# A change to a kernel

A Trainium2 kernel in raw Bass. Each change is traced through the code before it is run; then its result is given, and at the end why.

## The inputs

From the reference program:

~~~python
D_MODEL = 1024
BATCH = 1
SEQ = 256
DEPTH = 1
CHUNK = 64
EPS = 1e-6
D_CONV = D_MODEL
CONV_K = 31
SSM_EXPAND = 2
D_INNER = SSM_EXPAND * D_MODEL
SSM_HEADDIM = 64
SSM_HEADS = D_INNER // SSM_HEADDIM
SSM_GROUPS = 4
SSM_HPG = SSM_HEADS // SSM_GROUPS
SSM_STATE = 128
SSM_CONV_K = 4
N_BRANCHES = 2
IN_GLU = 2 * D_CONV
IN_Z = D_INNER
IN_XBC = D_INNER + 2 * SSM_GROUPS * SSM_STATE
IN_DT = SSM_HEADS
IN_GATE = N_BRANCHES * D_MODEL
D_IN_PROJ = IN_GLU + IN_Z + IN_XBC + IN_DT + IN_GATE
MOE_GROUPS = 8
MOE_EXPERTS_PER_GROUP = 8
N_EXPERTS = MOE_GROUPS * MOE_EXPERTS_PER_GROUP
MOE_TOP_K = 2
D_FF_EXPERT = D_MODEL // 2
MOE_BLOCK = 128
DEPTH_2 = 2
MLA_HEADS = 8
MLA_NOPE = 64
MLA_ROPE = 32
MLA_QK = MLA_NOPE + MLA_ROPE
MLA_V = 64
MLA_Q_RANK = 384
MLA_KV_RANK = 256
ROPE_BASE = 10000.0
Q_BLOCK = 128
GLA_HEADS = 4
GLA_DK = 64
GLA_DV = 128
GLA_GATE_RANK = 16
GLA_TAU = 16.0
GLA_CHUNK = 64
S5_CH = 512
S5_GROUP = 16
S5_GROUPS = S5_CH // S5_GROUP
S5_STATE = 64
def setup_inputs(seed=0):
    out = dict(first_inputs(seed))
    for name, value in second_inputs(seed + 1).items():
        if name != "x":
            out[name + "_2"] = value
    return out
def setup_inputs(seed=0):
    import zlib
    import numpy as np
    out = dict(_drawn_inputs(seed))
    spreads = {}
    factors = {'norm1_g': 7.474,
     'cv_dw_b': 8.0,
     'cv_ln_g': 8.0,
     'cv_ln_b': 8.0,
     'ssm_conv_b': 8.0,
     'd_skip': 99.575,
     'ssm_norm_g': 8.0,
     'b_grp': 8.0,
     'b_er': 7.026,
     'norm1_g_2': 2.864,
     'mla_q_norm_g_2': 8.0,
     'mla_kv_norm_g_2': 8.0,
     'mla_q_head_g_2': 8.0,
     'mla_k_head_g_2': 8.0,
     'gla_b_gate_2': 2.951,
     'gla_out_g_2': 5.898,
     's5_lam_re_2': 64.0,
     's5_lam_im_2': 16.573,
     's5_b_re_2': 31.744,
     's5_b_im_2': 31.768,
     's5_c_re_2': 32.36,
     's5_c_im_2': 32.544,
     's5_log_dt_2': 21.202,
     's5_b_glu_2': 58.622,
     'gate_b_2': 8.0,
     'norm2_g_2': 4.143}
    for name, (base, spread) in spreads.items():
        noise = np.random.default_rng([zlib.crc32(name.encode()), seed]).standard_normal(out[name].shape)
        drawn = base * np.exp(spread * noise) if base else spread * noise
        out[name] = jnp.asarray(drawn.astype(out[name].dtype))
    for name, factor in factors.items():
        out[name] = (out[name] * factor).astype(out[name].dtype)
    return out
~~~

## The kernel

This version passes the check below. Parts that the changes do not touch are left out, as marked.

~~~python
from contextlib import ExitStack
import numpy as np
import concourse.bass as bass
from concourse import mybir
F32 = mybir.dt.float32
I32 = mybir.dt.int32
U32 = mybir.dt.uint32
F32R = mybir.dt.float32r
ALU = mybir.AluOpType
ACT = mybir.ActivationFunctionType
AX = mybir.AxisListType
D = 1024
T = 256
NK = D // 128
NSLOT = 6
# ... lines 16 to 33 left out
CONST = [("ident", 128), ("ones", 128), ("amask", 128), ("lmask", 128), ("before", 128), ("iota", 256), ("upto", 64),
         ("kthr", 8), ("shift", 1), ("m64", 64), ("first", 2), ("id32", 32), ("cos", 32), ("sin", 32)]
ROWS = [("brt", 72), ("qhg0", 96), ("khg0", 96), ("qhg1", 96), ("khg1", 96)]
def offsets(table):
    at, out = 0, {}
    for name, width in table:
        out[name] = (at, width)
        at += width
    return out, at
AFTER = {
# ... lines 44 to 50 stand in the diff
    "gqk": ("mod", 12), "h_mid": ("mu", 1), "h_out": ("n1_scaled", 8), "head_sum": ("pads", 2), "hid_low": ("rest", 1), "hid_sq": ("taps", 8), "hid_sum": ("cs_parts", 1),
    "inner": ("ut", 8), "ket": ("uc_low", 8), "latent": ("uc_unit", 8), "mg": ("weighed", 32), "mg_low": ("xdt", 8), "n_low": ("y", 16),
    "n_mid": ("yc", 8), "neg_max": ("yc_low", 8), "oa": ("yz", 16), "ob": ("z_low", 8), "oc": ("zn", 16), "nl": ("eps", 2), "w_low": ("eps", 10), "outer": ("eps", 24),
}
class Line:
    def __init__(self, e, sem):
        self.e, self.sem, self.count, self.last = e, sem, {}, None
    def after(self, *results):
        for r in results:
# ... lines 60 to 64 left out
    def done(self, ins, sem=None):
# ... lines 66 to 85 left out
class Kernel:
    def __init__(self, nc, ctx, a, out):
        self.nc, self.ctx, self.a, self.out = nc, ctx, a, out
        self.sems = {}
        self.pb = [ctx.enter_context(nc.psum_tensor(f"pb{i}", [128, 512], F32)) for i in range(8)]
# ... lines 91 to 94 left out
        self.par_t, self.const_t, self.rows_t = self.sb("par", [128, pn]), self.sb("const", [128, cn]), self.sb("rows", [128, rn])
        self.par = lambda name: self.par_t[:, po[name][0]:po[name][0] + po[name][1]]
# ... lines 97 to 102 left out
        with ExitStack() as first:
            self.ring = first.enter_context(nc.sbuf_tensor("ring", [128, NSLOT, 4096], F32))
            self.ar = first.enter_context(nc.sbuf_tensor("ar", [128, 93, 256], F32))
# ... lines 106 to 112 left out
        self.held, self.bank = {}, {}
    def sb(self, name, shape, dt=F32):
        return self.ctx.enter_context(self.nc.sbuf_tensor(name, shape, dt))
    def s(self, name):
        name = AFTER[name][0] if name in AFTER else name
        if name not in self.sems:
            self.sems[name] = self.ctx.enter_context(self.nc.semaphore(f"s_{name}"))
        return self.sems[name]
    def at(self, name, n):
        return self.s(name), AFTER[name][1] + n if name in AFTER else n
    def tiles(self, at, n):
        return self.ar[:, at:at + n, :]
    def flat(self, at, n):
        return self.ar[:, :, :].rearrange("p a b -> p (a b)")[:, at * 256:at * 256 + n]
    def scratch(self, at, n):
        return self.ring[:, :, :].rearrange("p s n -> p (s n)")[:, 4 * 4096 + at * 256:4 * 4096 + at * 256 + n]
    def slot(self, i, shape):
        n = 1
        for d in shape[1:]:
            n *= d
        dst = self.ring[0:shape[0], i, 0:n]
        return dst.rearrange("p (k n) -> p k n", k=shape[1]) if len(shape) == 3 else dst
    def turn(self, e, out, x, n=128):
        return e.transpose(out, x, self.con("ident")[0:n, 0:n])
    def group(self, e, out, pairs):
        for i, (l, r) in enumerate(pairs):
# ... lines 139 to 150 left out
def token_sum(k, e, g, r, first, last):
    e.wait_ge(*k.at("square", g + 1))
    if first:
        e.wait_ge(*k.at("root", r))
    for tt in range(2):
        ins = e.matmul(k.pb[SUMS][:, tt:tt + 1], k.tiles(85 + g % 2, 1)[:, 0, 128 * tt:128 * tt + 128], k.con("ones")[:, 0:1],
                       start=(first and tt == 0), stop=(last and tt == 1))
    ins.then_inc(k.s("squared_sum"), 1)
def square_sum(k, e, g, r, first, last):
    e.wait_ge(*k.at("square", g + 1))
    if first and r:
        e.wait_ge(*k.at("root", r))
    e.matmul(k.pb[SUMS][:, 0:T], k.con("ones"), k.tiles(85 + g % 2, 1)[:, 0, :], start=first, stop=last).then_inc(k.s("squared_sum"), 1)
# ... lines 164 to 168 left out
def inverse_square(k, o, l):
    o.e.wait_ge(*k.at("squared_sum", SQ[f"mid{l}"] + 8))
    inv = k.tiles(88, 1)[:, 0, :]
    o.done(o.after().tensor_scalar(inv, k.pb[SUMS][:, 0:T], 1.0 / D, k.eps, ALU.mult, ALU.add), k.s("mid_mean"))
    o.done(o.after().reciprocal(inv, inv), k.s("mid_inverse"))
# ... lines 174 to 203 left out
AFTER.update({f"layer_slot{i}": (f"slot{i}", 16 * len(LOADS[i::4])) for i in range(4)})
# ... lines 205 to 212 left out
def mixer_slot(k, e, what, i, shape):
    n = LOADS.index((what, i))
    e.wait_ge(*k.at(f"slot{n % 4}", 16 * (n // 4 + 1)))
    return k.slot(n % 4, shape)
def mixer_sp(k, e):
    a, w_in = k.a, k.a["w_in"]
    e.dma_start(k.par_t[:, :], a["par"]).then_inc(k.s("par"), 16)
    e.dma_start(k.h[:, :, :], a["xT"].rearrange("(k p) n -> p k n", p=128)).then_inc(k.s("x"), 16)
    e.dma_start(k.const_t[:, :], a["const"]).then_inc(k.s("const"), 16)
    for n, (what, i) in enumerate(LOADS):
# ... lines 223 to 227 left out
        e.dma_start(k.slot(n % 4, [128, 8, wide]), w_tile(w, 0, 8, c0, c0 + wide)).then_inc(k.s(f"slot{n % 4}"), 16)
    for n, (what, i) in enumerate(TAIL_LOADS):
        if n < 2:
            e.wait_ge(*mixer_used(k, *last_in_slot(n)))
        else:
            e.wait_ge(*k.at("low", 2 * n - 2))
        src = {"cv": lambda: w_tile(a["w_cv_out"], 0, 8, 512 * i, 512 * i + 512),
               "ssm": lambda: w_tile(a["w_ssm_out"], 0, 16, 256 * i, 256 * i + 256),
               "mix": lambda: w_tile(a["w_mix_out"], 0, 8, 512 * i, 512 * i + 512)}[what]()
        e.dma_start(k.slot(n % 2, [128, 16, 256] if what == "ssm" else [128, 8, 512]), src).then_inc(k.s(f"raw{n % 2}"), 16)
    e.wait_ge(*k.at("mm_tail", 8))
    e.dma_start(k.flat(33, 576).rearrange("p (k n) -> p k n", n=72), a["w_rt"].rearrange("(k p) n -> p k n", p=128)).then_inc(k.s("w_rt"), 16)
class Mix:
    def __init__(self, k):
        self.n1, self.uc, self.xa, self.z, self.g = k.tiles(0, 8), k.tiles(8, 8), k.tiles(16, 24), k.tiles(40, 16), k.tiles(56, 16)
        self.ut = k.flat(72, 8 * 286).rearrange("p (b n) -> p b n", b=8)
        self.xt = k.flat(81, 3 * 259).rearrange("p (b n) -> p b n", b=3)
# ... lines 245 to 260 left out
def both_halves(k, low, high):
    first, second = (low, high) if low < high else (high, low)
    return k.act[:, first:second + 1:second - first, :]
def wide_product(k, e, b, wl, wh, both, xh, first, last):
    p = k.pb[b][:, :].rearrange("p (a n) -> p a n", a=2)
    if not last:
        e.matmul(p, wh, both, start=first, stop=False)
# ... lines 268 to 270 left out
def split_parts(k, j):
    i = LOADS.index(SPLIT[j]) % 4
    low, high = (k.raw[:, i, :] if i < 2 else k.parts[:, i - 2, :]), k.parts[:, 2 + j % 2, :]
    return k.slot(i, [128, 8, 512]), low.rearrange("p (k n) -> p k n", k=8), high.rearrange("p (k n) -> p k n", k=8)
def split_high(k, o, j, half):
    raw, low, high = split_parts(k, j)
    n = LOADS.index(SPLIT[j])
    o.e.wait_ge(*k.at(f"slot{n % 4}", 16 * (n // 4 + 1)))
# ... lines 279 to 282 left out
    o.done(o.e.activation(high[:, 4 * half:4 * half + 4, :], raw[:, 4 * half:4 * half + 4, :], ACT.Copy), k.s("w_high"))
def split_low(k, o, j, half):
    raw, low, high = split_parts(k, j)
    o.e.wait_ge(*k.at("w_high", 2 * j + half + 1))
    s = slice(4 * half, 4 * half + 4)
    o.done(o.e.tensor_tensor(low[:, s, :], raw[:, s, :], high[:, s, :].bitcast(F32), ALU.subtract), k.s("w_low"))
def halves(k, j, shape):
    n = shape[0] * shape[1]
    return [k.parts[:, 2 - 2 * (j % 2) + i, 0:n].rearrange("p (k n) -> p k n", k=shape[0]) for i in range(2)]
# ... lines 292 to 300 left out
def ada_columns(k, e, ring, blk):
    b = ring.take(("mod", blk))
    e.wait_ge(*k.at("ada_row", blk + 1))
    for i in range(2):
        ins = e.matmul(k.pb[b][:, i:4:2], k.scratch(17, 256)[:, 128 * i:128 * i + 128], k.con("first"), start=True, stop=True)
    ins.then_inc(k.s("ada_columns"), 1)
    ring.until(b, *k.at("mod", blk + 1))
def mixer_pe(k, e, emptied):
    m_ = Mix(k)
    n1, uc, xa, z = m_.n1, m_.uc, m_.xa, m_.z
    ring = Ring(e, [0, 1, 2, 3, 4, 5, 6], k.bank, emptied)
    e.wait_ge(*k.at("const", 16))
# ... lines 313 to 322 left out
    def projection(what, blk, i):
# ... lines 324 to 330 left out
        if (what, blk) not in SPLIT:
            return product(name, mixer_slot(k, e, what, blk, [128, 8, 512]) if i == 0 else k.slot(LOADS.index((what, blk)) % 4, [128, 8, 512]), 128 * i)
# ... lines 333 to 335 left out
        c = slice(128 * i, 128 * i + 128)
        for kt in range(8):
# ... lines 338 to 359 left out
    b, ins = product(("dt", 0), mixer_slot(k, e, "dt", 0, [128, 8, 128]), 0)
# ... lines 361 to 363 left out
    def filler():
# ... lines 365 to 370 left out
        else:
            w = k.slot(LOADS.index(("f", n // 4)) % 4, [128, 8, 512])
        b, ins = product(("f", n), w, 128 * (n % 4))
# ... lines 374 to 379 left out
    for i, x in enumerate((m_.dt[0:32, 0:128], m_.dt[0:32, 128:256], m_.cs[0:32, 0:128], m_.cs[0:32, 128:256], m_.rest)):
        ins = k.turn(e, k.pb[b][:, 32 * i:32 * i + 32], x, 32)
# ... lines 382 to 417 left out
    def group_sum(m):
# ... lines 419 to 421 left out
    for p in range(PAIRS + 1):
# ... lines 423 to 432 left out
        if p >= 2:
            group_sum(p - 2)
# ... lines 435 to 439 left out
    group_sum(PAIRS - 1)
# ... lines 441 to 447 left out
    def halved_product(n, w, c0, x, kt, late):
# ... lines 449 to 456 left out
        ins.then_inc(k.s("mm_tail"), 1)
# ... lines 458 to 462 left out
    for j in range(8):
        e.wait_ge(*k.at("low", 2 * j + 2))
# ... lines 465 to 486 left out
    b = ring.take(("const", 0))
    e.matmul(k.pb[b][:, 0:72], k.con("ones"), moe.const, start=True, stop=True).then_inc(k.s("mm_rt"), 1)
# ... lines 489 to 494 left out
def mixer_ac(k, e, o):
    m_ = Mix(k)
    n1, uc, xa, z, g = m_.n1, m_.uc, m_.xa, m_.z, m_.g
    e.wait_ge(*k.at("par", 16))
    e.wait_ge(*k.at("eps", 2))
    o.done(o.after().activation(k.sc, k.par("c"), ACT.Silu), k.s("silu_c"))
# ... lines 501 to 518 left out
        for half in range(2):
# ... lines 520 to 529 left out
    for half in range(2):
        split_high(k, o, 3, half)
    sw = k.par("sw").rearrange("p (m j) -> p m j", j=4)
    for m in range(24):
# ... lines 534 to 542 left out
        o.done(e.activation(xa[:, m, :], acc, ACT.Identity, scale=sw[:, m, 3:4], bias=k.par("sb")[:, m:m + 1]), k.s("xt"))
# ... lines 544 to 548 left out
    o.done(o.after().activation(m_.ex, m_.ex, ACT.Exp, scale=-1.0))
    o.done(o.after().activation(m_.ea, k.par("alog"), ACT.Exp))
    o.done(o.after().activation(m_.ex, m_.ex, ACT.Ln, bias=1.0), k.s("ln1p"))
# ... lines 552 to 617 left out
    for m in range(8):
        e.wait_ge(*k.at("uc_unit", m + 1))
        o.done(e.activation(uc[:, m, :], uc[:, m, :], ACT.Silu, scale=k.par("lng")[:, m:m + 1], bias=k.par("lnb")[:, m:m + 1]))
# ... lines 621 to 637 left out
def tail_high(k, o, j):
    shape = tail_shape(j)
    slot, landed = tail_raw(j)
    raw, (low, high) = k.slot(slot, [128] + shape), halves(k, j, shape)
    o.e.wait_ge(*k.at(f"raw{slot}", landed))
    if j >= 2:
        o.e.wait_ge(*k.at("mm_tail", TAIL_GROUPS[j - 2]))
# ... lines 645 to 650 left out
    s = shape[0] // 2
    for i in range(2):
        o.done(o.e.activation(high[:, s * i:s * i + s, :], raw[:, s * i:s * i + s, :], ACT.Copy), k.s("high"))
def tail_low(k, o, j):
    shape = tail_shape(j)
    raw, (low, high) = k.slot(tail_raw(j)[0], [128] + shape), halves(k, j, shape)
    s = shape[0] // 2
    for i in range(2):
        o.e.wait_ge(*k.at("high", 2 * j + i + 1))
        o.done(o.e.tensor_tensor(low[:, s * i:s * i + s, :], raw[:, s * i:s * i + s, :], high[:, s * i:s * i + s, :].bitcast(F32), ALU.subtract), k.s("low"))
def mixer_ve(k, e, o):
# ... lines 662 to 669 left out
    def ada_add(blk):
        e.wait_ge(*k.at("ada_columns", blk + 1))
        c0 = 4 * blk
        o.done(o.after().tensor_tensor(k.mod[:, c0:c0 + 4], k.pb[k.bank["mod", blk]][:, 0:4], k.par("bada")[:, c0:c0 + 4], ALU.add), k.s("mod"))
    e.wait_ge(*k.at("par", 16))
    for blk in range(4):
        ada_add(blk)
    o.done(o.after().scalar_tensor_tensor(m_.g1, k.mod[:, 8:16], 1.0, k.par("n1g"), ALU.add, ALU.mult))
# ... lines 678 to 685 left out
        for half in range(2):
            split_low(k, o, j, half)
    cw = k.par("cw").rearrange("p (m j) -> p m j", j=31)
    taps, ready, made = [0], [0], {}
    def run_taps(n):
        for _ in range(min(n, ready[0] - taps[0])):
            pair, t = divmod(taps[0], 62)
# ... lines 693 to 695 left out
            if j == 0:
                made[m] = o.done(e.tensor_scalar(uc[:, m, :], ut[:, m, 0:T], cw[:, m, 0:1], k.par("cb")[:, m:m + 1], ALU.mult, ALU.add))
# ... lines 698 to 715 left out
    sw = k.par("sw").rearrange("p (m j) -> p m j", j=4)
# ... lines 717 to 734 left out
    o.done(o.after().tensor_scalar(dt, k.pb[k.bank["dt", 0]][:, 0:T], k.par("dtb"), None, ALU.add), k.s("dt"))
# ... lines 736 to 738 left out
    for i in range(2):
        s = slice(128 * i, 128 * i + 128)
# ... lines 741 to 766 left out
    def gather(m):
        e.wait_ge(*k.at("mixed", 2 * m + 2))
        t = o.done(e.scalar_tensor_tensor(xa[:, m, :], xa[:, m, :], k.par("dsk")[:, m:m + 1], k.pb[k.bank["y", m]][:, 0:T], ALU.mult, ALU.add), k.s("y"))
# ... lines 770 to 772 left out
    def norm(grp):
# ... lines 774 to 777 left out
        for i in range(4):
            m = 4 * grp + i
            o.done(e.scalar_tensor_tensor(z[:, m, :], z[:, m, :], k.par("sng")[:, m:m + 1], inv, ALU.mult, ALU.mult), k.s("zn"))
# ... lines 781 to 823 left out
    for j in range(8):
        if j == 6:
            yc_low(7)
            o.done(e.scalar_tensor_tensor(g2, k.mod[:, 32:40], 1.0, k.par("n2g"), ALU.add, ALU.mult))
        if j == 7:
            e.wait_ge(*k.at("w_rt", 16))
            t = o.done(e.tensor_scalar(moe.const, moe.wr[:, 0, :], k.mod[:, 24:25], None, ALU.mult))
            for i in range(1, 8):
                t = o.done(o.after(t).scalar_tensor_tensor(moe.const, moe.wr[:, i, :], k.mod[:, 24 + i:25 + i], moe.const, ALU.mult, ALU.add),
# ... lines 833 to 835 left out
        for n in range(TAIL_GROUPS[j - 1] if j else 0, TAIL_GROUPS[j]):
            acc = k.pb[k.bank["tail", n]][:, 0:T]
            e.wait_ge(*k.at("mm_tail", n + 1))
# ... lines 839 to 849 left out
def mixer_po(k, e):
    e.wait_ge(*k.at("mod", 4))
    e.dma_start(k.rows_t[:, :], k.a["rows"].partition_broadcast(128).squeeze(1)).then_inc(k.s("rows"), 16)
    e.wait_ge(*k.at("mod", 8))
    e.wait_ge(*k.at("rows", 16))
    e.dma_start(k.shift.rearrange("(m q) -> q m", q=128), k.mod[:, 24:32], allow_slow_non_contiguous=True).then_inc(k.s("rows"), 16)
    e.wait_ge(*k.at("rows", 32))
    e.dma_start(k.misc[:, 208:216], k.shift.rearrange("(p k) -> p k", k=8)).then_inc(k.s("rows"), 16)
class Moe:
    def __init__(self, k):
        self.nt = k.flat(8, 2048).rearrange("p (t n) -> p t n", t=2)
        self.wr = k.flat(33, 576).rearrange("p (k n) -> p k n", n=72)
        self.at, self.f = 0, k.flat(38, 1280)
# ... lines 863 to 866 left out
        self.neg, self.ssum, self.gif, self.eif, self.eif2, self.dv, self.ex = (self.new(2) for _ in range(7))
# ... lines 868 to 870 left out
        self.asg = pair(64)
        self.cnt, self.nb, self.bend, self.bs = (self.new(1)[0:64, :] for _ in range(4))
        self.over, self.cmp, self.dg = self.new(8)[0:64, :], self.new(NMORE)[0:64, :], self.new(64)[0:64, :]
        self.pos, self.far, self.base, self.first = (pair(2) for _ in range(4))
        self.hg = k.tiles(24, 8)
        self.const, self.brt = self.ppr[:, 0, :, :].rearrange("p j n -> p (j n)")[:, 0:72], self.oh[:, 0, :, :].rearrange("p j n -> p (j n)")[:, 0:72]
        self.rl = k.flat(20, 256)
        self.inv, self.shift = k.tiles(88, 1)[:, 0, 0:2], k.misc[:, 208:216]
        self.xg = [k.tiles(4 * i, 4).rearrange("p a b -> p (a b)").rearrange("p (k n) -> p k n", n=128) for i in range(2)]
        self.hs = [k.flat(16 + 2 * i, 512) for i in range(2)]
        self.ht = [k.flat(20 + 2 * i, 512).rearrange("p (f n) -> p f n", f=4) for i in range(2)]
        self.yb = [k.flat(24 + 4 * i, 1024) for i in range(2)]
        self.sel = [k.flat(32 + i, 256).rearrange("p (t n) -> p t n", t=2) for i in range(2)]
        self.sw = [k.flat(34 + i, 256).rearrange("p (t n) -> p t n", t=2) for i in range(2)]
        self.swt = [k.flat(36 + i, 256) for i in range(2)]
        self.eq = k.flat(85, 512).rearrange("p (t j n) -> p t j n", t=2, j=2)
    def new(self, n):
        self.at += n
        return self.f[:, self.at - n:self.at]
# ... lines 890 to 906 stand in the diff
    for q in range(QUADS):
        if q == QUADS - 1:
            e.wait_ge(*k.at("table", 2))
            count = e.value_load(k.tab[0:1, NMORE:NMORE + 1], min_val=0, max_val=NMORE)
        quad(q)
    in_sections(k, e, quad, count, QUADS)
def in_sections(k, e, quad, count, q):
    with e.If(count > 4 * q - NEAR):
        quad(q)
        e.wait_ge(*k.at("combined", q))
        if q + 1 < NBLK // 4:
# ... lines 918 to 927 stand in the diff
            held["count"] = e.value_load(k.tab[0:1, NMORE:NMORE + 1], min_val=0, max_val=NMORE)
        if q >= NEAR // 4:
# ... lines 930 to 952 stand in the diff
    emptied[SUMS] = k.at("root", ROOT["h"] + 1)
    ring = Ring(e, [0, 1, 2, SUMS], k.bank, emptied)
    ones = k.con("ones")
    lg = ring.take(("lg", 0))
    e.wait_ge(*k.at("logits", 1))
    for tt in range(2):
        ins = k.turn(e, k.pb[lg][:, 72 * tt:72 * tt + 72], v.rl[0:72, 128 * tt:128 * tt + 128], 72)
    ins.then_inc(k.s("logits_turned"), 1)
    ring.until(lg, *k.at("lg", 3))
    for tt in range(2):
        for half in range(2):
# ... lines 964 to 968 left out
    for tt in range(2):
        b = ring.take(("place", tt))
        e.wait_ge(*k.at("asg", tt + 1))
        pairs = [(k.con("before"), v.asg[:, tt, :])] + [(ones, v.asg[:, 0, :])] * tt
# ... lines 973 to 975 left out
    k.group(e, k.pb[more][0:64, 0:1], [(v.asg[:, i, :], ones[:, 0:1]) for i in range(2)]).then_inc(k.s("counted"), 1)
    def count_more(step):
        p = k.pb[more]
        e.wait_ge(*k.at("blocks", step))
        if step == 1:
            k.group(e, p[0:64, 2:3], [(k.con("upto")[0:64, :], v.nb)]).then_inc(k.s("counted"), 1)
        else:
            e.matmul(p[0:1, 4:4 + NMORE], ones[0:64, 0:1], v.cmp, start=True, stop=True)
# ... lines 984 to 992 stand in the diff
            for b in range(3, 7):
                e.wait_ge(*emptied.pop(b))
        e.wait_ge(*k.at("swt", q + 1))
        e.wait_ge(*k.at("y_low", q + 1))
        e.wait_ge(*k.at("y_high", q + 1))
        for m in range(8):
            ins = e.matmul(moe_sum(k, m), v.yb[i][:, 128 * m:128 * m + 128], v.swt[i], start=(q == 0 and m % 2 == 0), stop=(q == QUADS - 1 and m % 2 == 1))
        ins.then_inc(k.s("moe_summed" if q == QUADS - 1 else "combined"), 1)
    def quad(q):
# ... lines 1002 to 1005 left out
        for half in range(2):
            b = ring.take(("xg", 2 * q + half))
            for m in range(4):
                kt = 4 * half + m
                ins = k.group(e, k.pb[b][:, 128 * m:128 * m + 128], [(v.nt[:, tt, kt:1024:8], v.sel[i][:, tt, :]) for tt in range(2)])
            ins.then_inc(k.s("mm_xg"), 1)
            ring.until(b, *k.at("xg", 2 * q + half + 1))
        if q == 0:
            count_more(1)
        elif q < QUADS:
            combine(q - 1)
        e.wait_ge(*k.at("xg", 2 * q + 2))
# ... lines 1018 to 1028 stand in the diff
            ring.until(b, *k.at("gated" if r else "silu_h", q + 1))
            if r == 0:
                b = ring.take(("swt", q))
                e.wait_ge(*k.at("sw", q + 1))
                for tt in range(2):
                    ins = k.turn(e, k.pb[b][:, 128 * tt:128 * tt + 128], v.sw[i][:, tt, :])
                ins.then_inc(k.s("sw_turned"), 1)
                ring.until(b, *k.at("swt", q + 1))
        b = ring.take(("ht", q))
        e.wait_ge(*k.at("gated", q + 1))
        for m in range(4):
            ins = k.turn(e, k.pb[b][:, 128 * m:128 * m + 128], v.hs[i][:, m:512:4])
        ins.then_inc(k.s("h_turned"), 1)
        ring.until(b, *k.at("ht", q + 1))
# ... lines 1043 to 1054 stand in the diff
        ring.until(yb[1], *k.at("y_high", q + 1))
        if q >= QUADS:
            combine(q)
    kept = {}
    all_quads(k, e, lambda q: (kept.update(emptied) if q == QUADS else None, quad(q)))
    combine(QUADS - 1)
    emptied.update(kept)
    e.wait_ge(*emptied.pop(SUMS))
    for m in range(8):
# ... lines 1064 to 1071 left out
def moe_ac(k, e, o):
# ... lines 1073 to 1082 left out
    for tt in range(2):
        e.wait_ge(*k.at("neg", tt + 1))
        o.done(o.after().activation(v.junk[:, tt, :], v.lg[:, tt, 0:8], ACT.Exp, bias=v.neg[:, tt:tt + 1], accum_out=v.ssum[:, tt:tt + 1]), k.s("group_sum"))
        e.wait_ge(*k.at("dv", tt + 1))
        o.done(o.after().activation(v.ex[:, tt:tt + 1], v.dv[:, tt:tt + 1], ACT.Exp), k.s("ex"))
    def quad(q):
# ... lines 1089 to 1091 left out
        e.wait_ge(*k.at("mm_13", 4 * q + 2))
# ... lines 1093 to 1099 left out
        e.wait_ge(*k.at("mm_2", 2 * q + 2))
        o.done(o.after().activation(v.yb[i][:, 0:512], k.pb[k.bank["yb", 2 * q]][:, :], ACT.Copy), k.s("y_low"))
    all_quads(k, e, lambda q: (o.after() if q == QUADS else None, quad(q)))
# ... lines 1103 to 1114 left out
def moe_ve(k, e, o):
    v = Moe(k)
    iota, lg = k.con("iota"), v.lg
    e.wait_ge(*k.at("rows", 16))
    e.wait_ge(*k.at("mm_rt", 1))
    o.done(o.after().tensor_tensor(v.brt, k.pb[k.bank["const", 0]][:, 0:72], k.row("brt"), ALU.add), k.s("lg"))
    o.done(e.tensor_tensor(k.misc[:, 20:28], k.par("fg"), k.par("n1g0"), ALU.mult))
    o.done(e.tensor_tensor(squared_gain(k), k.par("fg"), k.par("fg"), ALU.mult))
# ... lines 1123 to 1125 left out
    one = [slice(tt, tt + 1) for tt in both]
# ... lines 1127 to 1135 left out
    for tt in both:
        o.done(e.tensor_scalar(v.neg[:, one[tt]], v.gm[:, tt, 0:1], -1.0, None, ALU.mult), k.s("neg"))
# ... lines 1138 to 1151 left out
    for tt in both:
        o.done(o.after(t[tt]).tensor_tensor(v.asg[:, tt, :], v.oh[:, tt, 0, :], v.oh[:, tt, 1, :], ALU.add), k.s("asg"))
    for tt in both:
        o.done(e.tensor_tensor(v.dv[:, one[tt]], v.em2[:, tt, 0:1], v.em[:, tt, 0:1], ALU.subtract), k.s("dv"))
# ... lines 1156 to 1163 left out
    t = [o.done(o.after(t[tt], u[tt]).tensor_tensor(v.first[:, tt, :], v.pos[:, tt, :], v.base[:, tt, :], ALU.add)) for tt in both]
    for tt in both:
        o.done(o.after(t[tt]).scalar_tensor_tensor(v.first[:, tt, :], v.far[:, tt, :], 65536.0, v.first[:, tt, :], ALU.mult, ALU.add))
    def weights():
        e.wait_ge(*k.at("group_sum", 2))
# ... lines 1169 to 1173 left out
    def count_more(step):
# ... lines 1175 to 1186 left out
        else:
# ... lines 1188 to 1190 left out
            for tt in both:
# ... lines 1192 to 1194 left out
                o.done(o.after().tensor_scalar(v.far[:, tt, :], v.first[:, tt, :], float(BLKROWS * NEAR), None, ALU.is_lt))
# ... lines 1196 to 1198 left out
    def quad(q):
# ... lines 1200 to 1204 left out
        place = v.first if q < NEAR // 4 else v.dst
# ... lines 1206 to 1209 left out
        if q == 0:
            count_more(0)
            e.wait_ge(*k.at("rows", 48))
        for half in range(2):
            e.wait_ge(*k.at("mm_xg", 2 * q + half + 1))
            if q >= 2:
                e.wait_ge(*k.at("mm_13", 4 * (q - 1)))
            d = v.xg[i][:, 4 * half:4 * half + 4, :]
            shift = v.shift[:, 4 * half:4 * half + 4].unsqueeze(2).to_broadcast([128, 4, 128])
            o.done(o.after().tensor_tensor(d, k.pb[k.bank["xg", 2 * q + half]][:, :].rearrange("p (k n) -> p k n", n=128), shift, ALU.add), k.s("xg"))
# ... lines 1220 to 1231 left out
        e.wait_ge(*k.at("mm_13", 4 * q + 4))
        o.done(o.after().tensor_tensor(v.hs[i], v.hs[i], k.pb[k.bank["h", 2 * q + 1]][:, :], ALU.mult), k.s("gated"))
        e.wait_ge(*k.at("h_turned", q + 1))
        if q >= 2:
            e.wait_ge(*k.at("mm_2", 2 * (q - 1)))
        o.done(o.after().tensor_copy(v.ht[i].rearrange("p f n -> p (f n)"), k.pb[k.bank["ht", q]][:, :]), k.s("ht"))
        e.wait_ge(*k.at("mm_2", 2 * q + 2))
        if q >= 2:
            e.wait_ge(*k.at("combined", q - 1))
        o.done(o.after().tensor_copy(v.yb[i][:, 512:1024], k.pb[k.bank["yb", 2 * q + 1]][:, :]), k.s("y_high"))
    all_quads(k, e, lambda q: (o.after() if q == QUADS else None, quad(q)))
# ... lines 1243 to 1258 left out
def moe_square(k, m):
    return k.flat(16 + m % 4, 256)
# ... lines 1261 to 1270 left out
AT = {u[0]: i for i, u in enumerate(UNITS)}
NUNIT = len(UNITS)
def emptied(name, l):
    i = AT[name]
    on = UNITS[i][4]
    n = sum(u[4] == on for u in UNITS)
    return f"unit_{on}", l * n + sum(u[4] == on for u in UNITS[:i + 1])
# ... lines 1278 to 1304 left out
def weave(units, main, space, first_branch, settled=False, leading=False):
    units.upto("kpe1")
    for step, tiles in enumerate(TILES):
# ... lines 1308 to 1320 left out
def first_branch_of(step):
    at = sum(FIRST_BRANCH[:step])
    return range(at, at + FIRST_BRANCH[step]) if step >= 0 else range(0)
class Layer:
    def __init__(self, k, l):
# ... lines 1326 to 1329 left out
        self.gv = k.flat(37, 1024).rearrange("p (t n) -> p t n", t=2)
# ... lines 1331 to 1334 left out
        self.kt = k.scratch(8, 2048).rearrange("p (h n) -> p h n", h=8)
# ... lines 1336 to 1338 left out
        self.v = k.flat(65, 1024).rearrange("p (t h n) -> p t h n", t=2, h=8)
# ... lines 1340 to 1347 left out
        self.at = k.scratch(17, 512).rearrange("p (b n) -> p b n", b=2)
        self.gsq = k.scratch(20, 1024).rearrange("p (h n) -> p h n", h=4)
        self.groot, self.ginv = k.scratch(24, 256), k.scratch(0, 256)
        self.bt = [k.flat(57 + 2 * i, 512).rearrange("p (t n) -> p t n", t=4) for i in range(2)]
        self.ct = [k.flat(61 + 2 * i, 512).rearrange("p (s n) -> p s n", s=16) for i in range(2)]
        buf = [k.flat(69 + 2 * i, 512).rearrange("p (q n) -> p q n", q=2) for i in range(8)]
# ... lines 1354 to 1356 left out
        f = k.flat(83, 512)
        names = ("lr", "st", "a", "b", "kr", "r", "th", "dn", "e", "s1", "sh", "re", "im", "m2", "cr", "ci", "u", "w")
        self.p = {n: f[:, 16 * i:16 * i + 16] for i, n in enumerate(names)}
# ... lines 1360 to 1362 left out
        self.high = [k.act[:, 24 + m, :] for m in range(32)]
        self.low = [k.act[:, (56 + m if m < 24 else m - 24), :] for m in range(32)]
# ... lines 1365 to 1375 left out
def ff_source(a, l, j):
# ... lines 1377 to 1380 left out
    half, kb = divmod(j - 10, 4)
    return w_tile(a["w_ff2_2"][l], 8 * kb, 8 * kb + 8, 512 * half, 512 * half + 512)
class Slots:
# ... lines 1384 to 1386 left out
    def load(self, e, name, i, shape, src, used):
# ... lines 1388 to 1390 left out
        e.dma_start(self.k.slot(i, shape), src).then_inc(self.k.s(f"layer_slot{i}"), 16)
        self.k.held[self.l, name] = (i, self.count[i])
        self.free[i] = used
def unit_done(l, i):
    return "mm_unit", l * NUNIT + i + 1
def layer_sp(k, e, l, slots):
    a = k.a
    slots.l = l
    if l:
        slots.free = [("ff_low", 2 * NSPLIT * l - 2), ("ff_low", 2 * NSPLIT * l)] + 2 * [("mm_ff", 72 * l)]
    def columns(name, i):
        at = AT[name]
# ... lines 1403 to 1425 left out
    slots.load(e, "raw", 3, [128, 8, 512], ff_source(a, l, 0), ("ff_low", 2 * (NSPLIT * l + 1)))
# ... lines 1427 to 1429 left out
    for j in range(1, NSPLIT):
        if j < 3:
            e.wait_ge(*k.at(*slots.free[j % 2]))
        else:
            e.wait_ge(*k.at("ff_low", 2 * (NSPLIT * l + j - 1)))
        e.dma_start(k.slot(j % 2, [128, 8, 512]), ff_source(a, l, j)).then_inc(k.s(f"ff_raw{j % 2}"), 16)
def layer_pe(k, e, l, emptied_by):
    v = Layer(k, l)
    n = v.n
    ring, s5_ring, mla_ring = (Ring(e, banks, k.bank, emptied_by) for banks in ([0, 1], [2, 3], [5, 6, 7]))
    def landed(name, shape):
        i, count = k.held[l, name]
        e.wait_ge(*k.at(f"layer_slot{i}", count))
        return k.slot(i, shape)
    def unit_parts():
        for i, (name, cols, at, wide, on) in enumerate(UNITS):
            if cols:
                w = landed(name, [128, 8, cols[1] - cols[0]])
# ... lines 1448 to 1464 left out
            elif name[:-1] in ("kpe", "gv"):
                ts = slice(128 * int(name[-1]), 128 * int(name[-1]) + 128)
# ... lines 1467 to 1474 left out
    def project(tt, hb, what):
        ts, at = slice(128 * tt, 128 * tt + 128), 4 * l + 2 * tt + hb
        b = mla_ring.take((what, at))
        if what == "q":
            w = landed("wq", [128, 3, 768])
            k.group(e, k.pb[b][:, 0:384], [(v.cq[:, j, ts], w[:, j, 384 * hb:384 * hb + 384]) for j in range(3)]).then_inc(k.s("mm_q"), 1)
            mla_ring.until(b, *k.at("qm", at + 1))
        else:
            w = landed("wk", [128, 2, 1024])
# ... lines 1484 to 1494 left out
    def scores(step):
        tt, hb = divmod(step, 2)
        nk, ts = 128 * (tt + 1), slice(128 * tt, 128 * tt + 128)
# ... lines 1498 to 1508 left out
        for kt in range(step // 2 + 1):
# ... lines 1510 to 1515 left out
    def attend(step):
        tt, hb = divmod(step, 2)
# ... lines 1518 to 1524 left out
    def main(phase, i):
# ... lines 1526 to 1547 left out
        elif phase == "exp" and i == 0:
            w = landed("lr_gate", [16, 256])
# ... lines 1550 to 1557 left out
        elif phase == "intra":
# ... lines 1559 to 1561 left out
            for h in range(4):
                n, hp = h // 2, 64 * (h % 2)
                for c in range(4):
                    sp, col, s = 64 * (c % 2), 64 * (2 * n + c // 2), slice(64 * c, 64 * c + 64)
# ... lines 1566 to 1630 left out
    def inputs(u):
# ... lines 1632 to 1638 left out
        for q in range(2):
            s5_ring.until(both[q], *k.at("demodulated", 16 * l + 2 * u + q + 1))
        ins.then_inc(k.s("mm_in"), 1)
    def outputs(u):
# ... lines 1643 to 1645 left out
        for j, (z, i) in enumerate(((v.pr, 0), (v.pi, 0), (v.sx, 1), (v.sy, 1))):
# ... lines 1647 to 1650 left out
    def space(step, u):
# ... lines 1652 to 1658 left out
        elif step == "last" and u == 2:
            w = landed("glu", [128, 4, 512])
# ... lines 1661 to 1665 left out
    def branch(br, m, ring):
        name, x = BRANCHES[br][0], (v.oa, v.ob, v.oc)[br]
        w, at = landed(name, [128, 4, 1024]), 24 * l + 8 * br + m
# ... lines 1669 to 1678 left out
    ring = wide
# ... lines 1680 to 1684 left out
    def halved_product(b, j, i, x, first, last, late=None, late_from=0):
        wl, wh = halves(k, j, [8, 512])
        c0 = 128 * i
        for kt in range(8):
# ... lines 1689 to 1691 left out
            e.matmul(k.pb[b][:, 0:T], wh[:, kt, c0:c0 + 128], xh, start=(first and kt == 0), stop=False)
            e.matmul(k.pb[b][:, 0:T], wl[:, kt, c0:c0 + 128], xh, start=False, stop=False)
            ins = e.matmul(k.pb[b][:, 0:T], wh[:, kt, c0:c0 + 128], xl, start=False, stop=(last and kt == 7))
        ins.then_inc(k.s("mm_ff"), 1)
    mid = SQ[f"mid{l}"]
    for j in range(10):
        e.wait_ge(*k.at("ff_low", 2 * (NSPLIT * l + j + 1)))
        for i in range(4):
# ... lines 1700 to 1706 left out
            else:
# ... lines 1708 to 1712 left out
                ins.then_inc(k.s("mm_ff"), 1)
# ... lines 1714 to 1717 left out
    for half in range(2):
        bs = [wide.take(("ff2", 8 * l + 4 * half + i)) for i in range(4)]
        for kb in range(4):
            j = 10 + 4 * half + kb
            e.wait_ge(*k.at("ff_low", 2 * (NSPLIT * l + j + 1)))
            e.wait_ge(*k.at("hid_low", 32 * l + 8 * kb + 8))
            wl, wh = halves(k, j, [8, 512])
            for i in range(4):
                for kt in range(8):
                    m = 8 * kb + kt
                    ins = wide_product(k, e, bs[i], wl[:, kt, 128 * i:128 * i + 128], wh[:, kt, 128 * i:128 * i + 128], v.both[m], v.high[m],
                                       kb == 0 and kt == 0, kb == 3 and kt == 7)
                ins.then_inc(k.s("mm_ff"), 1)
# ... lines 1731 to 1744 left out
def ff_raw(k, e, l, j):
    if j == 0:
        i, count = k.held[l, "raw"]
        e.wait_ge(*k.at(f"layer_slot{i}", count))
        return k.slot(i, [128, 8, 512])
    e.wait_ge(*k.at(f"ff_raw{j % 2}", 16 * (9 * l + (j + 1) // 2 if j % 2 else 8 * l + j // 2)))
    return k.slot(j % 2, [128, 8, 512])
def ff_high(k, o, l, j):
    raw, (low, high) = ff_raw(k, o.e, l, j), halves(k, j, [8, 512])
    if j >= 2:
        o.e.wait_ge(*k.at("mm_ff", 72 * l + FF_GROUPS[j - 2]))
    elif j == 1:
        o.e.wait_ge(*k.at("ff_low", 2 * (NSPLIT * l + 1)))
# ... lines 1758 to 1762 left out
    for i in range(2):
        o.done(o.e.activation(high[:, 4 * i:4 * i + 4, :], raw[:, 4 * i:4 * i + 4, :], ACT.Copy), k.s("ff_high"))
def ff_low(k, o, l, j):
    raw, (low, high) = ff_raw(k, o.e, l, j), halves(k, j, [8, 512])
    for i in range(2):
        o.e.wait_ge(*k.at("ff_high", 2 * (NSPLIT * l + j) + i + 1))
        o.done(o.e.tensor_tensor(low[:, 4 * i:4 * i + 4, :], raw[:, 4 * i:4 * i + 4, :], high[:, 4 * i:4 * i + 4, :].bitcast(F32), ALU.subtract), k.s("ff_low"))
def space_steps_ac(k, e, o, l, part):
    p = Layer(k, l).p
    if part == 0:
        o.done(o.after().activation(p["st"], k.par(f"ldt{l}"), ACT.Exp), k.s("s5_step"))
# ... lines 1774 to 1778 left out
def space_steps_ve(k, e, o, l, part):
    p, li = Layer(k, l).p, k.par(f"lim{l}")
    def tt_(to, x, y, op, sem=None):
        o.done(o.after().tensor_tensor(to, x, y, op), sem)
    def ts_(to, x, s1, s2, op0, op1, sem=None):
        o.done(o.after().tensor_scalar(to, x, s1, s2, op0, op1), sem)
    def stt_(to, x, s1, y, op0, op1, sem=None):
        o.done(o.after().scalar_tensor_tensor(to, x, s1, y, op0, op1), sem)
    if part == 0:
        ts_(p["lr"], k.par(f"lre{l}"), -1e-4, None, ALU.min, ALU.bypass)
# ... lines 1789 to 1793 left out
    elif part == 1:
# ... lines 1795 to 1798 left out
    elif part == 2:
# ... lines 1800 to 1806 left out
    elif part == 3:
# ... lines 1808 to 1814 left out
    elif part == 4:
# ... lines 1816 to 1823 left out
def layer_ac(k, e, o, l):
# ... lines 1825 to 1828 left out
    def unit_parts():
        for i, (name, cols, at, wide, on) in enumerate(UNITS):
            if on == "ac":
                e.wait_ge(*k.at("mm_unit", NUNIT * l + i + 1))
                acc = k.pb[k.bank["unit", l, i]][:, 0:T]
                if name.startswith("gate"):
# ... lines 1835 to 1837 left out
                    o.done(e.activation(v.gate[:, m % 16, :], acc, ACT.Sigmoid, bias=k.par(f"gateb{l}")[:, m:m + 1]), k.s("unit_ac"))
# ... lines 1839 to 1858 left out
        elif phase in ("rope_k", "keep_k"):
# ... lines 1860 to 1903 left out
        o.done(o.after(t).activation(s, s, ACT.Sin, scale=6.283185))
# ... lines 1905 to 1933 left out
    for j in range(NSPLIT):
# ... lines 1935 to 1942 left out
        for i in range(4):
# ... lines 1944 to 1949 left out
            elif j < 10:
                m -= 8
                e.wait_ge(*k.at("mm_ff", 72 * l + 8 + m + 1))
# ... lines 1953 to 1958 left out
            elif j in (13, 17):
                m = 4 * (j // 17) + i
                e.wait_ge(*k.at("mm_ff", 72 * l + (56 if j == 13 else 72) - 3 + i))
# ... lines 1962 to 1978 left out
def layer_ve(k, e, o, l):
# ... lines 1980 to 1988 left out
        for i, (name, cols, at, wide, on) in enumerate(UNITS):
# ... lines 1990 to 2178 left out
            t = o.done(e.tensor_tensor(v.sy[:, q, :], vr, s[:, q, :], ALU.mult), k.s("demodulated"))
# ... lines 2180 to 2225 left out
        at = 24 * l + 8 * br + m
# ... lines 2227 to 2258 left out
    for j in range(NSPLIT):
# ... lines 2260 to 2271 left out
        for i in range(4):
            m = 4 * j + i
            if j < 2:
                e.wait_ge(*k.at("mm_ff", 72 * l + m + 1))
# ... lines 2276 to 2291 left out
            elif j in (13, 17):
                m = 4 * (j // 17) + i
                e.wait_ge(*k.at("out_half", 8 * l + m + 1))
# ... lines 2295 to 2303 left out
def layer_po(k, e, l):
    v = Layer(k, l)
    e.wait_ge(*(k.at("mm_ff", 72) if l else k.at("moe_summed", 1)))
    e.memset(k.flat(57, 2048), 0.0).then_inc(k.s("s5_zero"), 1)
    e.wait_ge(*k.at("s5_zero", l + 1))
    for i, part in enumerate(("re", "im")):
        sb, sc = k.a[f"s5b_{part}{l}"], k.a[f"s5c_{part}{l}"]
        for par in range(2):
            for q in range(4):
                p0 = 32 * q + 16 * par
                e.dma_start(v.bt[i][p0:p0 + 16, :, 64 * par:64 * par + 64], sb.rearrange("(t q) i p -> q i t p", q=8)[2 * q + par]).then_inc(k.s("s5_bc"), 16)
            e.dma_start(v.ct[i][64 * par:64 * par + 64, :, 16 * par:16 * par + 16], sc.rearrange("(s g) p i -> g p s i", g=2)[par]).then_inc(k.s("s5_bc"), 16)
# ... lines 2316 to 2320 left out
def build(nc, a, out):
    with ExitStack() as ctx:
        k = Kernel(nc, ctx, a, out)
        with nc.Block() as block:
            @block.sync
            def _(e):
# ... lines 2327 to 2329 left out
                e.wait_ge(*k.at("mm_2", 2 * QUADS))
# ... lines 2331 to 2361 left out
def lay_out(i):
# ... lines 2363 to 2369 left out
    rows = {"brt": np.concatenate([ij["b_grp"], ij["b_er"]])}
# ... lines 2371 to 2378 left out
        for part in ("re", "im"):
# ... lines 2380 to 2382 left out
    for name, (at, width) in offsets(PAR)[0].items():
        table[:cols[name].shape[0], at:at + width] = cols[name]
    line = np.zeros((1, sum(w for _, w in ROWS)), np.float32)
    for name, (at, width) in offsets(ROWS)[0].items():
# ... lines 2387 to 2423 left out
~~~

## The check

Each version is built for the chip and then run in the instruction-level simulator with its race detector on. The run must end, and the outputs must be finite and agree with the reference within bounds. A version can fail by a data race, a semaphore race, a deadlock, NaN or inf, wrong values, a read of memory that it has not written, or a refusal by the build. The simulator fills memory that was never written with NaN and refuses most reads of bytes that still belong to an earlier tile.

## Change 1, to the kernel above

~~~diff
--- before.py
+++ after.py
@@ -44,7 +44,7 @@
     "mm_branch": ("ada_columns", 12), "mm_gate": ("ada_rows", 12), "mm_glu": ("cb", 4), "mm_in": ("cs_row", 16), "mm_inner": ("dt_turned", 1),
     "mm_intra": ("mean_sum", 1), "mm_ket": ("mixed", 32), "mm_kv": ("mm_a", 8), "mm_o": ("mm_b", 8), "mm_out": ("mm_dt", 1), "mm_outer": ("mm_f", 32),
     "mm_pt": ("mm_x", 24), "mm_spread": ("mm_rt", 2), "ginv": ("tail", 24), "mm_q": ("x_turned", 8),
-    "mid_mean": ("neg", 2), "mid_inverse": ("dv", 2), "out_half": ("group_sum", 2), "demodulated": ("asg", 2), "expert12": ("par", 16), "expert13": ("x", 16), "expert14": ("const", 16), "ff_high": ("high", 16), "ff_low": ("low", 16), "mm_ff": ("mm_tail", 24),
+    "mid_mean": ("neg", 2), "mid_inverse": ("dv", 2), "out_half": ("group_sum", 2), "demodulated": ("asg", 2), "ff_high": ("high", 16), "ff_low": ("low", 16), "mm_ff": ("mm_tail", 24),
     "angle": ("ada_row", 12), "eb": ("exp", 32), "exped": ("ln1p", 1), "gate_ln": ("n1", 8), "nh": ("silu_c", 1), "w_high": ("silu_c", 9), "gelu": ("silu_c", 23), "glu": ("sg", 8),
     "groot": ("uc_high", 8), "gsq": ("xa", 24), "head_root": ("xt", 24), "mg_high": ("yc_high", 8), "n_high": ("z_high", 8), "hid_high": ("zg", 32),
     "at": ("centred", 8), "bc": ("col", 1), "branch": ("conv", 24), "fraction": ("dt", 1), "gate_in": ("gt", 4),
@@ -890,17 +890,21 @@
 QUADS = NEXP // 4
 GAINED = 2
 PLACES = 128
-EARLY = 9
-HALVES = 2 * NSLOT + 5
-def half_slot(k, n, shape):
-    n %= HALVES
-    if 4 <= n < EARLY:
-        home = k.flat(43 + 8 * (n - 4), 2048)
+MATRICES = 8
+def matrix_home(k, n, kt):
+    n %= MATRICES
+    if 2 <= n < 4:
+        home = k.flat(43 + 16 * (n - 2), 4096)
     else:
-        first, slot = (0, 0) if n < 4 else (EARLY, 4) if n < EARLY + 4 else (EARLY + 4, 2)
-        i, half = divmod(n - first, 2)
-        home = k.ring[:, slot + i, 2048 * half:2048 * half + 2048]
-    return home.rearrange("p (k n) -> p k n", k=shape[1])
+        home = k.ring[:, (0, 1, None, None, 4, 5, 2, 3)[n], :]
+    return home.rearrange("p (k n) -> p k n", k=kt)
+def in_halves(q, r):
+    return q == QUADS - 1 and r == 2
+def matrix_landed(n, half):
+    q, r = n // 12, n % 12 // 4
+    halved = in_halves(q, r)
+    before = sum(in_halves(m // 12, m % 12 // 4) for m in range(n % MATRICES, n, MATRICES))
+    return 16 * (n // MATRICES + 1 + before + (half if halved else 0))
 def in_pair(q):
     return q % 2 if q < QUADS else 0
 def all_quads(k, e, quad):
@@ -918,10 +922,10 @@
             in_sections(k, e, quad, count, q + 1)
 def moe_sp(k, e):
     a = k.a
+    held = {}
     def used(n):
-        q, r, half = n // 24, n % 24 // 8, n % 8 // 4
-        return k.at("mm_13", 4 * q + 2 * r + half + 1) if r < 2 else k.at("mm_2", 2 * q + half + 1)
-    held = {}
+        q, r = n // 12, n % 12 // 4
+        return k.at("mm_13", 4 * q + 2 * r + 2) if r < 2 else k.at("mm_2", 2 * q + 2)
     def quad(q):
         if q == NEAR // 4:
             e.wait_ge(*k.at("table", 2))
@@ -930,23 +934,24 @@
             xs = [e.value_load(k.tab[0:1, 4 * q - NEAR + j:4 * q - NEAR + j + 1], min_val=0, max_val=NEXP - 1) for j in range(4)]
             filled = [held["count"] > 4 * q - NEAR + j for j in range(4)]
         for r, name in enumerate(("w1", "w3", "w2")):
-            kt = 4 if r < 2 else 2
-            for half in range(2):
+            kt = 8 if r < 2 else 4
+            rows = [slice(0, kt // 2), slice(kt // 2, kt)] if in_halves(q, r) else [slice(0, kt)]
+            for part in rows:
                 for j in range(4):
-                    n = 24 * q + 8 * r + 4 * half + j
-                    if n >= HALVES:
-                        e.wait_ge(*used(n - HALVES))
+                    n = 12 * q + 4 * r + j
+                    if n >= MATRICES:
+                        e.wait_ge(*used(n - MATRICES))
                     elif n == 0:
                         e.wait_ge(*k.at("low", 16))
-                    elif n in (EARLY, EARLY + 4):
-                        e.wait_ge(*k.at("mm_tail", 20 if n == EARLY else 24))
+                    elif n in (4, 6):
+                        e.wait_ge(*k.at("mm_tail", 20 if n == 4 else 24))
                     w = a[name][4 * q + j:4 * q + j + 1] if q < NEAR // 4 else a[name][bass.ds(xs[j], 1)]
-                    src = w.rearrange("a (p k) n -> p (a k) n", p=128)[:, kt * half:kt * half + kt, :]
-                    home = half_slot(k, n, [128, kt, 2048 // kt])
+                    src = w.rearrange("a (p k) n -> p (a k) n", p=128)[:, part, :]
+                    home = matrix_home(k, n, kt)[:, part, :]
                     if q < NEAR // 4:
-                        e.dma_start(home, src).then_inc(k.s(f"expert{n % HALVES}"), 16)
+                        e.dma_start(home, src).then_inc(k.s(f"expert{n % MATRICES}"), 16)
                     else:
-                        e.dma_start(home, src, cond=filled[j]).then_inc(k.s(f"expert{n % HALVES}"), 16)
+                        e.dma_start(home, src, cond=filled[j]).then_inc(k.s(f"expert{n % MATRICES}"), 16)
     all_quads(k, e, quad)
 def moe_pe(k, e, emptied):
     v = Moe(k)
@@ -984,9 +989,9 @@
             e.matmul(p[0:1, 4 + NMORE:5 + NMORE], v.nb, ones[0:64, 0:1], start=True, stop=True)
             e.matmul(p[:, PLACES:PLACES + 64], ones[0:64, :], v.dg, start=True, stop=True).then_inc(k.s("counted"), 1)
             ring.until(more, *k.at("dst", 2))
-    def slot(n, shape):
-        e.wait_ge(*k.at(f"expert{n % HALVES}", 16 * (n // HALVES + 1)))
-        return half_slot(k, n, shape)
+    def matrix(n, half, kt):
+        e.wait_ge(*k.at(f"expert{n % MATRICES}", matrix_landed(n, half)))
+        return matrix_home(k, n, kt)
     def combine(q):
         i = in_pair(q)
         if q == 0:
@@ -1018,11 +1023,11 @@
         for r in range(2):
             b = ring.take(("h", 2 * q + r))
             for half in range(2):
-                w = [slot(24 * q + 8 * r + 4 * half + j, [128, 4, 512]) for j in range(4)]
+                w = [matrix(12 * q + 4 * r + j, half, 8) for j in range(4)]
                 for m in range(4):
                     kt = 4 * half + m
                     for j in range(4):
-                        ins = e.matmul(k.pb[b][32 * j:32 * j + 32, :], v.xg[i][:, kt, 32 * j:32 * j + 32], w[j][:, m, :], start=(kt == 0), stop=(kt == 7))
+                        ins = e.matmul(k.pb[b][32 * j:32 * j + 32, :], v.xg[i][:, kt, 32 * j:32 * j + 32], w[j][:, kt, :], start=(kt == 0), stop=(kt == 7))
                 ins.then_inc(k.s("mm_13"), 1)
             if q == 0 and r == 0:
                 count_more(2)
@@ -1043,12 +1048,12 @@
         e.wait_ge(*k.at("ht", q + 1))
         yb = [ring.take(("yb", 2 * q + c)) for c in range(2)]
         for half in range(2):
-            w = [slot(24 * q + 16 + 4 * half + j, [128, 2, 1024]) for j in range(4)]
+            w = [matrix(12 * q + 8 + j, half, 4) for j in range(4)]
             for m in range(2):
                 kt = 2 * half + m
                 for c in range(2):
                     for j in range(4):
-                        ins = e.matmul(k.pb[yb[c]][32 * j:32 * j + 32, :], v.ht[i][:, kt, 32 * j:32 * j + 32], w[j][:, m, 512 * c:512 * c + 512],
+                        ins = e.matmul(k.pb[yb[c]][32 * j:32 * j + 32, :], v.ht[i][:, kt, 32 * j:32 * j + 32], w[j][:, kt, 512 * c:512 * c + 512],
                                        start=(kt == 0), stop=(kt == 3))
             ins.then_inc(k.s("mm_2"), 1)
         ring.until(yb[0], *k.at("y_low", q + 1))
~~~

### Trace

1. The diff, hunk by hunk.
 - `AFTER`: the aliases `expert12`, `expert13` and `expert14`, onto `par`, `x` and `const`, are removed.
 - Constants: 17 half-matrix homes become `MATRICES = 8`, given by `matrix_home`. New helpers are `in_halves` and `matrix_landed`.
 - `moe_sp`: `used` now counts whole matrices. The load loop issues one DMA per matrix, except for `w2` of quad `QUADS - 1`, which is issued as two DMAs on the semaphore `expert{n % 8}`.
 - `moe_pe`: `slot` becomes `matrix`, with waits from `matrix_landed`.
 - Both product loops: the weight index becomes `kt` in place of `m`.

2. Semaphore names. The new names are `expert0` to `expert7`. None is in the printed `AFTER`, so each gets its own semaphore from 0. The three removed aliases had offsets 16, and the new names need none. The printed lines show no other use of `expert12` to `expert14`. There are fewer semaphores than before, so this closes.

3. Homes. `(0, 1, None, None, 4, 5, 2, 3)[n]` sends n = 0, 1 to ring slots 0, 1. n = 2 goes to `k.flat(43, 4096)`, tiles 43 to 58, and n = 3 to `k.flat(59, 4096)`, tiles 59 to 74. n = 4, 5 go to ring 4, 5, and n = 6, 7 to ring 2, 3. The eight homes are disjoint, and the tiles lie inside the former range 43 to 82. Views: 4096 / 8 = 512 columns for `w1` and `w3`, and 4096 / 4 = 1024 for `w2`. The source `(p k)` with p = 128 gives k = 8 for 1024 rows and 4 for 512 rows. Shapes agree.

4. First fills. Does a fill overwrite bytes that the mixer tail still reads? n = 0 waits `low` at 16, and n = 1, 2, 3 follow on the same issuing engine. This covers the raw slots 0 and 1 and the same tiles the removed homes covered behind the same wait. n = 4 waits `mm_tail` 20 before ring 4, as the removed `EARLY` line did for slot 4; n = 6 waits 24 before ring 2. n = 5 and n = 7 follow those waits. Each wait still stands before the first write of its pair.

5. Reuse. n = 8 (q 0, r 2, j 0) goes to home 0 and waits `used(0)`, which is `mm_13` at 2: both halves of r = 0 finished. Middle: n = 100 is q 8, r 1; `used(92)` is q 7, r 2, so `mm_2` at 16, the second increment of quad 7. With `NEXP` 64 (its line is left out; the reference has 64 experts), `QUADS` is 16. Last quad: n = 188 waits `used(180)`, q 15, r 0, `mm_13` at 62, the end of that round. No read of a home is open when it is refilled.

6. Can the issuer and TensorE block each other? Quad 0 needs n = 0 to 3 for r = 0 and 4 to 7 for r = 1, all loaded with no wait on the experts' products. n = 8 to 11 need only r = 0 done. Every wait points to an earlier round, so there is no cycle.

7. Product indices. `w[j][:, kt, :]` with kt = 4·half + m runs 0 to 7 over the 8-row view. For `w2`, kt = 2·half + m runs 0 to 3. Operand slices `v.xg[i][:, kt, ...]` and `v.ht[i][:, kt, ...]` match. A second call of `matrix` for an unsplit load repeats the same wait value, which is harmless. This closes.

8. Landing counts as totals. For n = 4, `matrix_landed` gives 16·1 = 16. For n = 100, n % 8 = 4, n // 8 = 12, before = 0: 16·13 = 208, and the loads n = 4, 12, ..., 100 are 13. For n = 188: n // 8 = 23, before = 0; half 0 gives 384 and half 1 gives 400. Earlier loads on `expert4` are 23, total 368; the two halves bring it to 400. For n = 196 (a section quad) before = 1, so 16·26 = 416, which equals 23 + 2 + 1 loads. The totals are right.

9. Is the value 384 tied to the first half alone? In the last quad the loop is `for part in rows: for j in range(4)`. The issue order is part 0 of n = 188, 189, 190, 191, then part 1 of the same four. Part 1 of n = 188 meets `if n >= MATRICES: e.wait_ge(*used(n - MATRICES))`, the same `mm_13` 62 that part 0 has met. Nothing waits on `expert4` or on a product of the first half before the second `e.dma_start(home, src).then_inc(k.s(f"expert{n % MATRICES}"), 16)`. Both DMAs of each matrix can therefore be in flight together, and both raise `expert4`.

10. What the reader sees. TensorE at half 0 does `e.wait_ge(*k.at("expert4", 384))` and then reads rows 0 and 1 of the home. The counter stands at 368 and must gain 16. The Trainium skill's DMA page (Bandwidth & Descriptors) states that engines finish independently, that completion is not FIFO per issuing engine, and that when two DMAs in flight share a semaphore a wait for the first can be met partly by increments of the second. So a mixture such as 10 from part 0 and 6 from part 1 reaches 384 while some of part 0's rows are missing. The matmul would then read the former `w1` bytes of n = 180.

11. Does some other wait on TensorE close this? Before these products it waits `ht` at q + 1, which follows `gated` and so the r = 1 products; none of these depends on the `w2` DMAs. The half 1 wait at 400 is sound because it needs all 32 increments, but it comes after the half 0 reads. The same holds for n = 189 to 191 on `expert5` to `expert7`. The suspicion stands.

12. Contrast with unsplit loads: load n on `expert{n % 8}` is issued only after `used(n - 8)`, a product that itself waited for load n - 8's full count. One load is in flight per semaphore there. The split is the only place that loses this property, and it is in a quad that always runs.

13. Weighing. Homes, reuse waits, totals and indices hold. The intermediate value 384 on `expert4` to `expert7` can be met by increments of either of two unordered DMAs. The primary fault is in the semaphore; a stale read of the weight rows is its consequence and would rank behind it. The forecast is that the race detector reports a semaphore race at the last quad's `w2` waits. Some doubt remains in how the detector treats two DMAs issued in order on one queue.

Verdict before the run: it fails with a semaphore race (chance of passing: 20 in 100).

### Result

The version failed with a semaphore race.

~~~text
SemaphoreRace: PE (I-7881) waits for semaphore $122 s_expert4 >= 384, which can be met by SP (I-1699) (incremented it to 384) and also by SP (I-1717) (incremented it to 400): on hardware the wait may pass after either.
~~~

## Trying a fix

Steps 9 and 10 found it: I-1699 and I-1717 are the two `w2` parts for n = 188, raising `s_expert4` to 384 and 400, and I-7881 is the half 0 wait. The second parts need their own semaphores, so both halves can stay in flight.

~~~diff
--- before.py
+++ after.py
@@ -902,8 +902,7 @@
     return q == QUADS - 1 and r == 2
 def matrix_landed(n, half):
-    q, r = n // 12, n % 12 // 4
-    halved = in_halves(q, r)
-    before = sum(in_halves(m // 12, m % 12 // 4) for m in range(n % MATRICES, n, MATRICES))
-    return 16 * (n // MATRICES + 1 + before + (half if halved else 0))
+    if half and in_halves(n // 12, n % 12 // 4):
+        return f"expert{MATRICES + n % 4}", 16
+    return f"expert{n % MATRICES}", 16 * (n // MATRICES + 1)
 def in_pair(q):
     return q % 2 if q < QUADS else 0
@@ -937,5 +936,5 @@
             kt = 8 if r < 2 else 4
             rows = [slice(0, kt // 2), slice(kt // 2, kt)] if in_halves(q, r) else [slice(0, kt)]
-            for part in rows:
+            for half, part in enumerate(rows):
                 for j in range(4):
                     n = 12 * q + 4 * r + j
@@ -950,5 +949,5 @@
                     home = matrix_home(k, n, kt)[:, part, :]
                     if q < NEAR // 4:
-                        e.dma_start(home, src).then_inc(k.s(f"expert{n % MATRICES}"), 16)
+                        e.dma_start(home, src).then_inc(k.s(matrix_landed(n, half)[0]), 16)
                     else:
                         e.dma_start(home, src, cond=filled[j]).then_inc(k.s(f"expert{n % MATRICES}"), 16)
@@ -991,5 +990,5 @@
             ring.until(more, *k.at("dst", 2))
     def matrix(n, half, kt):
-        e.wait_ge(*k.at(f"expert{n % MATRICES}", matrix_landed(n, half)))
+        e.wait_ge(*k.at(*matrix_landed(n, half)))
         return matrix_home(k, n, kt)
     def combine(q):
~~~

Second parts raise `expert8` to `expert11` once, to 16; first parts alone bring `expert4` to `expert7` to 384. For n = 196 the total becomes 400, and that load waits `mm_2` 32, behind both halves' reads. Four more semaphores make twelve expert semaphores, fewer than the fourteen unaliased names of the 17-home version. The remaining risk is a fault in the homes or section quads that the first report hid. Chance of passing: 90 in 100.

The patched version failed with a semaphore race.

~~~text
SemaphoreRace: PE (I-7881) waits for semaphore $122 s_expert4 >= 384, which can be met by SP (I-1699) (incremented it to 384) and also by SP (I-1717) (incremented it to 400): on hardware the wait may pass after either.
~~~

### A second try, on top of the first

The first try's cause holds, but its patch fell short: the message is unchanged. Only the unconditional `e.dma_start(home, src)` took the name from `matrix_landed`; the `cond=filled[j]` branch kept `k.s(f"expert{n % MATRICES}")`. `NEAR` is defined on a left-out line; I-1717 still raising `s_expert4` to 400 indicates that quad 15 is not below `NEAR // 4`, so both `w2` parts of n = 188 take that branch. The 24th increment on `expert4` is part 0, 384, by I-1699; the 25th is part 1, 400, by I-1717. Part 1 still raises `expert4`, so I-7881 still races; the reader already expects part 1 on `expert8`. The conditional DMA must name its semaphore through `matrix_landed` too; it is the only other printed issuer of these loads.

~~~diff
--- before.py
+++ after.py
@@ -951,5 +951,5 @@
                         e.dma_start(home, src).then_inc(k.s(matrix_landed(n, half)[0]), 16)
                     else:
-                        e.dma_start(home, src, cond=filled[j]).then_inc(k.s(f"expert{n % MATRICES}"), 16)
+                        e.dma_start(home, src, cond=filled[j]).then_inc(k.s(matrix_landed(n, half)[0]), 16)
     all_quads(k, e, quad)
 def moe_pe(k, e, emptied):
~~~

Both branches now send second parts to `expert8` through `expert11`, at 16, and first parts to `expert4` through `expert7`, at 384. Section loads have `half` 0 and keep their names; n = 196 reaches 400 only after `mm_2` 32. The conditional loads must still raise their semaphores when not filled, as the earlier version's counts already required. A fault in the new homes could still have been hidden behind this race. Chance of passing: 90 in 100.

The patched version passed the check.

The patched version passed the check and was not run on a chip. The patch cures the fault: both parts of each split `w2` load can stay in flight, and nothing of the change is given up except four more semaphores. The first forecast's "first parts alone bring `expert4` to `expert7` to 384" was false of its own patch, which left the conditional branch unchanged. Its sentence that second parts raise `expert8` to `expert11` and its total of 400 for n = 196 were false for the same reason. That patch silently guessed at the left-out `NEAR`; the runs bear out the second try's reading.

## Why change 1 failed

For a wait for at least a count, an uncounted increment is safe when it is ordered after the wait or after the counted increments; part 1's was ordered after neither. The Trainium skill's DMA page states that two DMAs in flight on one semaphore can jointly meet a wait meant for the first.

The original kernel gave the two halves different semaphores, since n and n + 4 differ modulo `HALVES` = 17.

A run on a chip could go wrong too: the page reports stale partitions on trn2 from such sharing in one test program. This kernel was not run on a chip.

The trace in hindsight. The forecast was right. Steps 9, 10 and 12 decided it, and their finding holds. Step 9 quotes the unconditional `e.dma_start(home, src)`; the runs show that quad 15 issues its loads in the branch with `cond=filled[j]`, so step 10's "the former `w1` bytes of n = 180" holds only where the loads of n = 180 and n = 188 are filled. Where the loads of n = 188 are filled, the semaphore finding does not depend on which branch issues them.

Step 5 rested on the left-out `NEXP`; the message's 384 on `s_expert4` fits n = 188 and so 16 quads. The doubt in step 13, how the detector treats two DMAs issued in order on one queue, is settled for this wait: it does not count that order between their increments.

Step 8's 416 for n = 196 held for the failing version; in the patched version the wait is 400, for 23 + 1 + 1 loads.

To carry over. When two DMAs raise the same semaphore, as when one load is split, check whether any reader waits for the count between them. If so, the second DMA's increments must be ordered after that wait or after the first's full count, or the reader must wait for the count of both, or each DMA needs its own semaphore. Where several branches can issue such a load, a change of semaphore must reach every branch that does.
